# A change to a kernel

A Trainium2 kernel in raw Bass. Each change is traced through the code before it is run; then its result is given, and at the end why.

## The inputs

From the reference program:

~~~python
D_MODEL = 1024
BATCH = 1
SEQ = 512
DEPTH = 1
D_MIX = D_MODEL
D_ATTN = D_MIX // 2
N_ATTN_HEADS = 8
HEAD_DIM = D_ATTN // N_ATTN_HEADS
D_CONV = D_MIX - D_ATTN
CONV_WIDTH = 31
Q_BLOCK = 128
D_IN_PROJ = 3 * D_ATTN + N_ATTN_HEADS + 2 * D_CONV
N_KEYS = 128
N_EXPERTS = N_KEYS * N_KEYS
PEER_HEADS = 8
PEER_QUERY_DIM = 256
PEER_HALF = PEER_QUERY_DIM // 2
PEER_TOPK = 16
PEER_CHUNK = 128
D_PLE = 256
EPS = 1e-6
LN_EPS = 1e-5
kernel_name = "hymba_fox_conformer_peer_layer"
_drawn_inputs = setup_inputs
def setup_inputs(seed: int = 0) -> dict:
    key = jax.random.key(seed)
    ks = jax.random.split(key, 24)
    f32 = jnp.float32
    nrm = lambda k, shape, sc: jax.random.normal(k, shape, f32) * sc
    gain = lambda k, shape: 1.0 + 0.05 * jax.random.normal(k, shape, f32)
    L = DEPTH
    return {
        "x": nrm(ks[0], (BATCH, SEQ, D_MODEL), 1.0),
        "p": nrm(ks[1], (DEPTH, BATCH, SEQ, D_PLE), 1.0),
        "ln_mix": gain(ks[2], (L, D_MODEL)),
        "w_in": nrm(ks[3], (L, D_MODEL, D_IN_PROJ), D_MODEL ** -0.5),
        "b_fgate": 2.0 + 0.5 * jax.random.normal(ks[4], (L, N_ATTN_HEADS), f32),
        "q_norm": gain(ks[5], (L, HEAD_DIM)),
        "k_norm": gain(ks[6], (L, HEAD_DIM)),
        "conv_w": nrm(ks[7], (L, CONV_WIDTH, 1, D_CONV), CONV_WIDTH ** -0.5),
        "conv_b": nrm(ks[8], (L, D_CONV), 0.02),
        "conv_ln_g": gain(ks[9], (L, D_CONV)),
        "conv_ln_b": nrm(ks[10], (L, D_CONV), 0.02),
        "attn_out_norm": gain(ks[11], (L, D_ATTN)),
        "conv_out_norm": gain(ks[12], (L, D_CONV)),
        "w_out": nrm(ks[13], (L, D_MIX, D_MODEL), D_MIX ** -0.5),
        "ln_ffn": gain(ks[14], (L, D_MODEL)),
        "w_peer_q": nrm(ks[15], (L, D_MODEL, PEER_HEADS * PEER_QUERY_DIM), D_MODEL ** -0.5),
        "sub_keys1": nrm(ks[16], (L, N_KEYS, PEER_HALF), PEER_HALF ** -0.5),
        "sub_keys2": nrm(ks[17], (L, N_KEYS, PEER_HALF), PEER_HALF ** -0.5),
        "expert_u": nrm(ks[18], (L, N_EXPERTS, D_MODEL), D_MODEL ** -0.5),
        "expert_v": nrm(ks[19], (L, N_EXPERTS, D_MODEL), PEER_HEADS ** -0.5),
        "ln_pl": gain(ks[20], (L, D_MODEL)),
        "w_pl_gate": nrm(ks[21], (L, D_MODEL, D_MODEL), D_MODEL ** -0.5),
        "w_pl_proj": nrm(ks[22], (L, D_PLE, D_MODEL), D_PLE ** -0.5),
    }
def setup_inputs(seed=0):
    import zlib
    import numpy as np
    out = dict(_drawn_inputs(seed))
    spreads = {}
    factors = {'conv_ln_b': 3.472, 'ln_pl': 8.0}
    for name, (base, spread) in spreads.items():
        noise = np.random.default_rng([zlib.crc32(name.encode()), seed]).standard_normal(out[name].shape)
        drawn = base * np.exp(spread * noise) if base else spread * noise
        out[name] = __import__('jax').numpy.asarray(drawn.astype(out[name].dtype))
    for name, factor in factors.items():
        out[name] = (out[name] * factor).astype(out[name].dtype)
    return out
~~~

## The kernel

This version passes the check below. Parts that the changes do not touch are left out, as marked.

~~~python
from contextlib import ExitStack
import concourse.bass as bass
from concourse import mybir
from concourse.alu_op_type import AluOpType as ALU
F32, F32R, BF16, U32 = mybir.dt.float32, mybir.dt.float32r, mybir.dt.bfloat16, mybir.dt.uint32
ACT = mybir.ActivationFunctionType
AX = mybir.AxisListType
P = 128
D = 1024
S = 512
TT = S // P
KC = D // P
DA = 512
CC = DA // P
H = 8
DH = DA // H
# ... lines 17 to 19 left out
NK = 128
PLE = 256
EPS, LN_EPS = 1e-6, 1e-5
NEG = -1e38
PROJ = 0
GLU = PROJ + PLE // P
FG = GLU + 2 * CC
QK = FG + 1
VV = QK + 2 * CC
WO = VV + CC
PQ = WO + KC
EU = PQ + 2 * PH
EV = EU + NK
GA = EV + NK
END = GA + KC
# ... lines 35 to 40 stand in the diff
GW = GT * CHUNK
UT = 4
UNITS = P // UT
UCHUNK = CHUNK // UT
URING = 4
C_LNMIX, C_LNFFN, C_LNPL, C_YG = 0, KC, 2 * KC, 3 * KC
C_QN = 4 * KC
C_KN = C_QN + 1
C_BF = C_KN + 1
C_CB = C_BF + 1
C_CW = C_CB + CC
C_END = C_CW + CC * CW
N_CONSTS = 26
def slot(s):
    return s % RING
def hybrid_layer(nc, x, pT, stream, cols, rows, keysT, out, act_dram, gate_dram):
    ctx = ExitStack()
    with ctx:
# ... lines 59 to 62 left out
        xs = sb("xs", [P, TT, D])
        pp = sb("pp", [P, TT, D])
        raw = sb("raw", [P, RING, D])
        whi = sb("whi", [P, RING, D], F32R)
        wlo = sb("wlo", [P, RING, D], F32R)
        ahi = sb("ahi", [P, KC, S], F32R)
        alo = sb("alo", [P, KC, S], F32R)
# ... lines 70 to 81 left out
        ps = ctx.enter_context(nc.psum_tensor("ps", [P, 8, S], F32))
# ... lines 83 to 105 left out
        with ExitStack() as only_projection:
# ... lines 107 to 109 left out
            p_hi = ob("p_hi", [P, PLE // P, S], F32R)
            p_lo = ob("p_lo", [P, PLE // P, S], F32R)
# ... lines 112 to 174 left out
        chi = sb("chi", [P, 4, S], F32R)
        clo = sb("clo", [P, 4, S], F32R)
# ... lines 177 to 184 left out
        hi_done, lo_done = sem("hi_done"), sem("lo_done")
        mm_done = sem("mm_done")
        rows_done = sem("rows_done")
        p_hi_done, p_lo_done = sem("p_hi_done"), sem("p_lo_done")
        pp_act, pp_dve = sem("pp_act"), sem("pp_dve")
        NORMS = ("x", "y", "h1", "h2")
# ... lines 191 to 210 left out
        h1_done, h2_done = sem("h1_done"), sem("h2_done")
# ... lines 212 to 222 left out
        cf_done, chi_done, clo_done = sem("cf_done"), sem("chi_done"), sem("clo_done")
        sg_done, sgp_pre, ov_done = sem("sg_done"), sem("sgp_pre"), sem("ov_done")
        out_done = [sem(f"out_done{i}") for i in range(4)]
        def wait(e, sm, value, g=None, per=STEP):
            e.wait_ge(sm, value if g is None else g * per + value)
        def turn(n, g, per=STEP):
            return n if g is None else g * per + n
        def split_hi(act, s, g=None):
            if s >= END:
                return
            wait(act, w_in[slot(s)], 16 * (s // RING + 1), g, 16 * STEP // RING)
            if s >= RING:
                wait(act, mm_done, s - RING + 1, g)
            act.activation(whi[:, slot(s)], raw[:, slot(s)], ACT.Copy).then_inc(hi_done, 1)
        def split_lo(dve, s, g=None):
            if s >= END:
                return
            wait(dve, hi_done, s + 1, g)
            dve.tensor_tensor(wlo[:, slot(s)], raw[:, slot(s)], whi[:, slot(s)], ALU.subtract).then_inc(lo_done, 1)
        def u_tile(pe, s, bank, g=None):
            wait(pe, lo_done, s + 1, g)
            wh = whi[:, slot(s)].rearrange("p (k c) -> p k c", k=KC)
            wl = wlo[:, slot(s)].rearrange("p (k c) -> p k c", k=KC)
            for k in range(KC):
                pe.matmul(ps[:, bank], wl[:, k], ahi[:, k], start=(k == 0), stop=False)
# ... lines 248 to 269 stand in the diff
            if name == "y":
                return (att, yc)[g][:, t]
            return xs[:, t]
        def groups(name):
            return 2 if name == "y" else 1
        def width(name):
            return D // groups(name)
        squares = {n: 0 for n in NORMS}
        def norm_act_squares(act, name, t, gs=None):
            n = NORMS.index(name)
            for g in range(groups(name)) if gs is None else gs:
                half = squares[name] % groups(name)
                if squares[name] >= groups(name):
                    act.wait_ge(sq_done[name], squares[name] - groups(name) + 1)
                squares[name] += 1
                act.activation(junk[:, half * width(name):(half + 1) * width(name)], norm_src(name, t, g),
                               ACT.Square, accum_out=ss[:, n, t, g:g + 1]).then_inc(sq_done[name], 1)
        def norm_act_root(act, name, t):
            n, G = NORMS.index(name), groups(name)
            act.wait_ge(ms_done[name], t + 1)
            act.activation(sd[:, n, t, :G], ms[:, n, t, :G], ACT.Sqrt).then_inc(sd_done[name], 1)
        def norm_dve_mean(dve, name, t):
            n, G = NORMS.index(name), groups(name)
            dve.wait_ge(sq_done[name], G * (TT if name == "y" else t + 1))
            dve.tensor_scalar(ms[:, n, t, :G], ss[:, n, t, :G], 1.0 / width(name), EPS, ALU.mult,
                              ALU.add).then_inc(ms_done[name], 1)
        def norm_dve_diag(dve, name, t):
            n, G = NORMS.index(name), groups(name)
            dve.wait_ge(sd_done[name], t + 1)
            dve.reciprocal(rs[:, n, t, :G], sd[:, n, t, :G]).then_inc(rs_done[name], 1)
            dve.wait_ge(rs_done[name], t + 1)
            for g in range(G):
                dve.tensor_scalar(diag[:, t, g], ident[:], rs[:, n, t, g:g + 1], None,
                                  ALU.mult).then_inc(diag_done[name], 1)
        def norm_pe(pe, name, pair):
            G = groups(name)
            for i in range(2):
                t = 2 * pair + i
                pe.wait_ge(diag_done[name], G * (t + 1))
                for b in range(4):
                    for c in range(2):
                        k = 2 * b + c
                        g, col = (k // 4, k % 4) if G == 2 else (0, k)
                        last = pe.matmul(ps[:, 4 * pair + b, (2 * c + i) * P:(2 * c + i + 1) * P],
                                         norm_src(name, t, g)[:, col * P:(col + 1) * P], diag[:, t, g],
                                         start=True, stop=True)
                    if i == 1:
                        last.then_inc(tr_done[name], 1)
        GAIN = {"x": C_LNMIX, "y": C_YG, "h1": C_LNFFN, "h2": C_LNPL}
        def norm_dst(buf, t, b):
            return buf[:, 4 * b:4 * b + 4, t * P:(t + 1) * P]
        def norm_part(n, c):
            pair, b = n // 4, n % 4
            return 2 * b + c, slice(2 * c * P, 2 * (c + 1) * P), slice(2 * pair * P, 2 * (pair + 1) * P)
        def norm_act_hi(act, name, n):
            act.wait_ge(tr_done[name], n + 1)
            for c in range(2):
                k, part, tok = norm_part(n, c)
                last = act.activation(ahi[:, k, tok], ps[:, n, part], ACT.Copy,
                                      scale=colc[:, GAIN[name] + k:GAIN[name] + k + 1])
            last.then_inc(nhi_done[name], 1)
        def norm_dve_lo(dve, name, n):
            dve.wait_ge(nhi_done[name], n + 1)
            for c in range(2):
                k, part, tok = norm_part(n, c)
                last = dve.scalar_tensor_tensor(alo[:, k, tok], ps[:, n, part],
                                                colc[:, GAIN[name] + k:GAIN[name] + k + 1], ahi[:, k, tok],
                                                ALU.mult, ALU.subtract)
# ... lines 338 to 362 stand in the diff
        def units(j):
            return [(j - 4) * 4 + i for i in range(4)] if 4 <= j < 4 + UNITS // 4 else []
        block = ctx.enter_context(nc.Block())
        @block.sync
        def _(sp):
            def load(s, g=None):
                if s >= END:
                    return
                if s >= RING:
                    wait(sp, lo_done, s - RING + 1, g)
                sp.dma_start(raw[:, slot(s)], stream[turn(s, g)]).then_inc(w_in[slot(s)], 16)
            sp.dma_start(p_raw[:], pT).then_inc(p_in, 16)
            load(0)
            load(1)
            for t in range(TT):
                sp.dma_start(xs[:, t], x[t * P:(t + 1) * P, :]).then_inc(x_in[t], 16)
            sp.dma_start(colc[:], cols).then_inc(col_in, 16)
            sp.dma_start(lnrows[:], rows).then_inc(row_in, 16)
            for s in range(2, EU):
                load(s)
                if s == WO + 3:
# ... lines 384 to 388 left out
            def load_group(n, g=None):
                b = n % 2
                if g is None:
# ... lines 392 to 397 left out
            for s in range(EV, EV + RING - 1):
# ... lines 399 to 406 left out
            load(EV + RING - 1)
            for i in range(RING):
                sp.wait_ge(h_stored[i], 16 * NK // RING)
            with sp.Fori(0, NK // STEP - 1) as g:
                for j in range(STEP):
                    load(EV + RING + j, g)
# ... lines 413 to 415 left out
            for s in range(EV + NK - STEP + RING, END):
                load(s)
                m = s - EV - RING
# ... lines 419 to 421 left out
            for n in range(2 * TT):
                t, half = n // 2, n % 2
                sp.wait_ge(ov_done, n + 1)
                sp.dma_start(out[t * P:(t + 1) * P, half * S:(half + 1) * S], ov[:, n % 4]).then_inc(out_done[n % 4], 16)
# ... lines 426 to 467 left out
        def _(act):
            def v_copy(n):
                act.wait_ge(v_tr, n + 1)
                act.activation(vt[:, :, n * P:(n + 1) * P], ps[:, 4 + n % 2].rearrange("p (t c) -> p t c", t=TT),
                               ACT.Copy).then_inc(vt_done, 1)
            act.wait_ge(p_in, 16)
            act.activation(p_hi[:], p_raw[:], ACT.Copy).then_inc(p_hi_done, 1)
            for s in range(2):
                split_hi(act, s)
            for t in range(TT):
                act.wait_ge(x_in[t], 16)
                norm_act_squares(act, "x", t)
            for t in range(TT):
# ... lines 481 to 489 stand in the diff
            for n in range(2 * TT):
                norm_act_hi(act, "x", n)
            act.wait_ge(consts, N_CONSTS)
            for s in range(GLU, WO):
                split_hi(act, s + LEAD)
                if s < FG:
                    if (s - GLU) % 2 == 0:
                        c = (s - GLU) // 2
                        act.wait_ge(mm_done, s + 1)
                        if c >= 2:
                            act.wait_ge(glu_done, c - 1)
                        act.activation(sig[:, c % 2], ps[:, 0], ACT.Sigmoid).then_inc(sig_done, 1)
                elif s == FG:
                    act.wait_ge(mm_done, s + 1)
# ... lines 504 to 511 left out
                elif s < VV:
                    n = s - QK
                    act.wait_ge(mm_done, s + 1)
# ... lines 515 to 517 left out
                    act.activation(qk[:, n], ps[:, s % 2], ACT.Copy).then_inc(qkraw_done, 1)
                else:
# ... lines 520 to 524 left out
                    act.wait_ge(mm_done, s + 1)
                    if n >= 2:
                        act.wait_ge(v_tr, n - 1)
                    act.activation(vT[:, n % 2], ps[:, s % 2], ACT.Copy).then_inc(vT_done, 1)
# ... lines 529 to 531 left out
            for i in range(len(HEADS) + 1):
# ... lines 533 to 549 left out
                if i >= 1:
# ... lines 551 to 555 left out
                    act.activation(pT_sb[:, (i - 1) % 2, :n], ps[:, 4 + (i - 1) % 2, :n],
                                   ACT.Copy).then_inc(pT_done, 1)
                if i == len(HEADS) - 2:
                    act.wait_ge(att_done, 2 * (TT - 1))
                    for t in range(TT - 1):
                        norm_act_squares(act, "y", t, [0])
            act.activation(warm[:], epsc[:, 0:1], ACT.Sqrt)
            for t in range(TT):
                act.wait_ge(yc_done, t + 1)
                norm_act_squares(act, "y", t, [1])
            act.wait_ge(att_done, 2 * TT)
            norm_act_squares(act, "y", TT - 1, [0])
            for t in range(TT):
                norm_act_root(act, "y", t)
            act.wait_ge(mm_done, WO)
# ... lines 571 to 578 stand in the diff
                    split_hi(act, s + LEAD)
                    act.wait_ge(mm_done, s + 1)
                    if n >= 2:
                        act.wait_ge(sc_mm, n - 1)
                    act.activation(qp[:, n % 2], ps[:, s % 2], ACT.Copy).then_inc(u_free, 1)
                if n >= 1:
                    act.wait_ge(sc_mm, n)
                    act.activation(sc[:, :, (n - 1) * NK:n * NK],
                                   ps[:, 2 + (n - 1) % 2].rearrange("p (t k) -> p t k", t=TT),
                                   ACT.Copy).then_inc(sc_done, 1)
            def gelu(n, g=None):
                wait(act, mm_done, EU + n + 1, g)
                if n >= RING:
                    wait(act, h_stored[n % RING], 16 * (n // RING), g, 16 * STEP // RING)
# ... lines 593 to 595 left out
            def routing_turn(it, g=None):
                if it >= 1:
                    wait(act, st_used, it, g, 1)
                act.activation(st[:], sc[:, turn(it, g, 1)].rearrange("p (h k) -> p h k", k=NK),
                               ACT.Copy).then_inc(st_done, 1)
                for j in range(STEP):
                    split_hi(act, EU + it * STEP + j + LEAD, g)
# ... lines 603 to 609 left out
            def gate_turn(it, g=None):
                for j in range(STEP):
                    if j == 1:
# ... lines 613 to 615 left out
                        act.activation(egs[:], egb[:, turn(it, g, 1)], ACT.Copy).then_inc(egs_done, 1)
                    split_hi(act, EU + (TT + it) * STEP + j + LEAD, g)
                    gelu((TT + it) * STEP + j, g)
                    if j == 2:
# ... lines 620 to 622 left out
                        act.activation(egT[:], ps[:, 6, 0:3 * P].rearrange("p (n t) -> p n t", n=3),
                                       ACT.Copy).then_inc(egT_done, 1)
                    for u in units(j):
# ... lines 626 to 630 left out
                        tok = (u % UCHUNK) * UT
                        act.activation(gst[:, buf, :, tok:tok + UT].rearrange("p e t -> p t e"),
                                       ps[:, 2 + u % 4].rearrange("p (t e) -> p t e", t=UT),
                                       ACT.Copy).then_inc(g_out, 1)
                        if u % UCHUNK == UCHUNK - 1:
                            wait(act, g_out, k + 1, g, UNITS)
                            act.dma_start(gate_dram[turn(k // UCHUNK, g, P // CHUNK)],
                                          gst[:, buf].rearrange("p e t -> p (e t)")).then_inc(g_stored[buf], 16)
            gate_turn(0)
            with act.Fori(0, TT - 1) as g:
                gate_turn(1, g)
            def coef_hi(m, g=None):
                if m >= NK:
                    return
                wait(act, cf_done, m + 1, g)
                if m >= 4:
                    wait(act, mm_done, EV + m - 3, g)
# ... lines 648 to 654 stand in the diff
            for m in range(CLEAD):
                coef_hi(m)
            expert_v_turn(0)
            with act.Fori(0, NK // STEP - 2) as g:
# ... lines 659 to 664 stand in the diff
            for n in range(2 * TT):
                wait_rows(act, END - 1, n // 2)
                if n >= 2:
                    act.wait_ge(ov_done, n - 1)
                act.activation(sg[:, n % 2], ps[:, n], ACT.Sigmoid).then_inc(sg_done, 1)
        @block.vector
        def _(dve):
            dve.wait_ge(p_hi_done, 1)
            dve.tensor_tensor(p_lo[:], p_raw[:], p_hi[:], ALU.subtract).then_inc(p_lo_done, 1)
            for s in range(2):
                split_lo(dve, s)
            for t in range(TT):
                norm_dve_mean(dve, "x", t)
            dve.wait_ge(consts, N_CONSTS)
            for t in range(TT):
# ... lines 680 to 688 stand in the diff
            dve.tensor_scalar(qgain[:], colc[:, C_QN:C_QN + 1], DH ** -0.5, None, ALU.mult).then_inc(qgain_done, 1)
            for n in range(2 * TT):
                norm_dve_lo(dve, "x", n)
            conv = [0]
            def conv_taps(count, channels):
                for _ in range(count):
                    n = conv[0]
                    if n >= channels * CW:
                        return
                    conv[0] += 1
                    c, w = n // CW, n % CW
                    src = glu[:, c, w:w + S]
                    tap = colc[:, C_CW + c * CW + w:C_CW + c * CW + w + 1]
                    if w == 0:
                        dve.wait_ge(glu_done, c + 1)
                        dve.tensor_scalar(cy[:, c], src, tap, colc[:, C_CB + c:C_CB + c + 1], ALU.mult,
                                          ALU.add).then_inc(conv_done, 1)
                    else:
                        dve.wait_ge(conv_done, n)
                        dve.scalar_tensor_tensor(cy[:, c], src, tap, cy[:, c], ALU.mult,
                                                 ALU.add).then_inc(conv_done, 1)
# ... lines 710 to 726 left out
            for s in range(GLU, WO):
                split_lo(dve, s + LEAD)
                if s < FG and (s - GLU) % 2 == 1:
                    c = (s - GLU) // 2
                    dve.wait_ge(mm_done, s + 1)
                    dve.wait_ge(sig_done, c + 1)
                    dve.tensor_tensor(glu[:, c, CW - 1:], ps[:, 1], sig[:, c % 2], ALU.mult).then_inc(glu_done, 1)
                if s == FG + 1:
# ... lines 735 to 740 left out
                    dve.tensor_tensor_scan(negf[:, 0], fz[:, 2], fz[:, 2], 0.0, ALU.add,
# ... lines 742 to 749 left out
                if s > GLU + 1:
                    conv_taps(5 if s < VV else 3, max(0, min(CC, (s - GLU) // 2)))
            for n in range(2 * CC):
                qk_norm(n)
            def heads_out(q, b):
                k, hs = 2 * q + b, slice(q * H + 4 * b, q * H + 4 * b + 4)
# ... lines 756 to 770 left out
            def ln_scale(t):
# ... lines 772 to 779 left out
                dve.tensor_tensor(yc[:, t], yc[:, t], lnrows[:, 1], ALU.add).then_inc(ln_out, 1)
# ... lines 781 to 783 left out
            for i in range(len(HEADS) + 2):
# ... lines 785 to 791 left out
                    heads_out((i - 2) // H, (i - 2) // 4 % 2)
                if i < LN_AT:
                    conv_taps(CC * CW if i == LN_AT - 1 else 2, CC)
                elif i < LN_AT + TT:
                    ln_center(i - LN_AT)
                elif LN_AT + 5 <= i < LN_AT + 5 + TT:
                    ln_scale(i - LN_AT - 5)
                elif i in (LN_AT + 9, LN_AT + 10):
                    for t in (0, 1) if i == LN_AT + 9 else (2, 3):
                        swish(t)
            for t in range(TT):
                norm_dve_mean(dve, "y", t)
            for t in range(TT):
                norm_dve_diag(dve, "y", t)
# ... lines 806 to 813 stand in the diff
            def routing_turn(it, g=None):
                n = [0]
                def step(ins):
                    n[0] += 1
                    ins.then_inc(rt_a, 1)
                    return n[0]
                def need(k):
                    dve.wait_ge(rt_a, k)
                def top16(top_at, idx_at, src, rest):
                    k = [step(dve.max(top_at(r)[:, 0:8], src(r))) for r in range(len(rest))]
                    need(k[-1])
                    k = [step(dve.match_replace(rest[r], top_at(r)[:, 0:8], src(r), NEG)) for r in range(len(rest))]
                    for r in range(len(rest)):
# ... lines 827 to 830 left out
                    for r in range(len(rest)):
                        last = step(dve.max_index(idx_at(r)[:, 8:16], top_at(r)[:, 8:16], rest[r]))
                    return last
                def candidates(h0):
                    shape = [P, PH // 2, TOP, TOP]
                    return step(dve.tensor_tensor(
                        cand[:], v16[:, h0:h0 + 4, 0].unsqueeze(3).broadcast_to(shape),
                        v16[:, h0:h0 + 4, 1].unsqueeze(2).broadcast_to(shape), ALU.add))
                def resolve(h0):
                    hs = slice(h0, h0 + 4)
# ... lines 841 to 845 left out
                    for half in range(2):
                        need(k)
                        k = step(dve.tensor_tensor(
                            eq[:], abf[:, half, hs].unsqueeze(3).broadcast_to(shape),
                            iota[:, 0:TOP].unsqueeze(1).unsqueeze(1).broadcast_to(shape), ALU.is_equal))
                        need(k)
                        k = step(dve.tensor_tensor(
                            eq[:], eq[:], i16f[:, hs, half].unsqueeze(2).broadcast_to(shape), ALU.mult))
                        need(k)
                        k = step(dve.tensor_reduce(
                            egk[:, half, h0 * TOP:(h0 + 4) * TOP].rearrange("p (h j) -> p h j", h=4), eq[:],
                            AX.X, ALU.add))
# ... lines 858 to 861 left out
                for j in range(STEP):
                    split_lo(dve, EU + it * STEP + j + LEAD, g)
                    if j < PH:
                        last = top16(lambda r: v16[:, j, r], lambda r: i16[:, j, r], lambda r: st[:, 2 * j + r],
                                     [st2[:, 0], st2[:, 1]])
                        if j == PH - 1:
                            need(last)
                            dve.tensor_copy(i16f[:], i16[:]).then_inc(st_used, 1)
                    else:
# ... lines 871 to 875 left out
                        last = top16(lambda r: vs[:, h], lambda r: ic[:, h],
                                     lambda r: cand[:, h % 4].rearrange("p a b -> p (a b)"), [cand2[:]])
                        if h == PH - 1:
                            need(last)
                            dve.tensor_tensor(vd[:], vs[:], vs[:, :, 0:1].broadcast_to([P, PH, TOP]),
                                              ALU.subtract).then_inc(vd_done, 1)
                        if h % 4 == 3:
                            need(last)
                            last = resolve(h - 3)
                wait(dve, vexp_done, it + 1, g, 1)
                k = step(dve.tensor_reduce(vsum[:], vd[:], AX.X, ALU.add))
# ... lines 887 to 913 left out
            def one_hot_rows(u, it, g):
                k = UNITS * it + u
                tok = slice(UT * u, UT * (u + 1))
# ... lines 917 to 919 left out
                dve.tensor_tensor(eq1[:, k % 2], iota4[:], key_t[:, 0, tok].unsqueeze(1).broadcast_to(shape),
# ... lines 921 to 923 left out
                dve.tensor_tensor(oh2[:, u % URING], iota4[:], key_t[:, 1, tok].unsqueeze(1).broadcast_to(shape),
                                  ALU.is_equal)
                wait(dve, eq1_done, k + 1, g, UNITS)
                dve.tensor_tensor(oh1[:, u % URING], eq1[:, k % 2].unsqueeze(1).broadcast_to([P, 3, NK, UT]),
                                  gate_t[:, :, tok].unsqueeze(2).broadcast_to([P, 3, NK, UT]),
                                  ALU.mult).then_inc(oh_done, 1)
            def gate_turn(it, g=None):
                for j in range(STEP):
                    split_lo(dve, EU + (TT + it) * STEP + j + LEAD, g)
# ... lines 933 to 943 left out
            def coef_make(m, g=None):
                if m >= NK:
                    return
                if m % GT == 0:
                    b, turns = (m // GT) % 2, STEP // GT // 2
                    wait(dve, hq_in[b], 16 * (m // GT // 2 + 1), g, 16 * turns)
                    wait(dve, gq_in[b], 16 * (m // GT // 2 + 1), g, 16 * turns)
                if m >= 2:
                    wait(dve, clo_done, m - 1, g)
                a, w = coef(m)
                dve.tensor_tensor(cf[:, m % 2].rearrange("p (c t) -> p c t", c=S // CHUNK), a, w,
                                  ALU.mult).then_inc(cf_done, 1)
            def coef_lo(m, g=None):
                if m >= NK:
                    return
                wait(dve, chi_done, m + 1, g)
# ... lines 960 to 966 stand in the diff
                dve.wait_ge(g_stored[b], 16 * S // CHUNK // 2)
            for m in range(CLEAD):
                coef_make(m)
                coef_lo(m)
            expert_v_turn(0)
            with dve.Fori(0, NK // STEP - 2) as g:
# ... lines 973 to 978 stand in the diff
                t, half = n // 2, n % 2
                part = slice(half * S, (half + 1) * S)
                dve.wait_ge(sg_done, n + 1)
                dve.tensor_tensor(sg[:, n % 2], sg[:, n % 2], pp[:, t, part], ALU.mult).then_inc(sgp_pre, 1)
                dve.wait_ge(sgp_pre, n + 1)
                if n >= 4:
                    dve.wait_ge(out_done[n % 4], 16 * (n // 4))
                dve.tensor_tensor(ov[:, n % 4], sg[:, n % 2], xs[:, t, part], ALU.add).then_inc(ov_done, 1)
# ... lines 987 to 997 stand in the diff
                pe.wait_ge(sqk_done, n + 1)
                pe.matmul(ps[0:2 * H, 2], blk[:, n], sq[:, n % 2], start=(n == 0),
                          stop=(n == 2 * CC - 1)).then_inc(qk_sum, 1)
            def qk_spread(n):
                pe.wait_ge(r3_done, 6)
                if n == 0:
                    pe.wait_ge(rt_done, 1)
                if n >= 4:
                    pe.wait_ge(qk_done, n - 3)
                pe.matmul(ps[:, QK_BANKS[n % 4]], selq[:, n], r3[:], start=True, stop=True).then_inc(qk_rms, 1)
            def v_transpose(n):
                pe.wait_ge(vT_done, n + 1)
                if n >= 2:
                    pe.wait_ge(vt_done, n - 1)
                for t in range(TT):
                    last = pe.transpose(ps[:, 4 + n % 2, t * P:(t + 1) * P], vT[:, n % 2, t * P:(t + 1) * P], ident[:])
                last.then_inc(v_tr, 1)
            def bank_wait(s):
                p = s - 2
                if p < GLU:
                    return
                if p < FG:
                    c = (p - GLU) // 2
                    pe.wait_ge(glu_done if (p - GLU) % 2 else sig_done, c + 1)
                elif p == FG:
                    pe.wait_ge(f_act, 1)
                elif p < VV:
# ... lines 1025 to 1027 left out
            for s in range(GLU, WO):
# ... lines 1029 to 1040 left out
            def att_logits(i):
                q, h = HEADS[i]
                n, rows_h = (q + 1) * P, slice((h % 2) * DH, (h % 2 + 1) * DH)
# ... lines 1044 to 1050 left out
            def att_transpose(i):
# ... lines 1052 to 1055 left out
                for k in range(q + 1):
                    last = pe.transpose(ps[:, 4 + i % 2, k * P:(k + 1) * P], pr[:, i % 3, k * P:(k + 1) * P], ident[:])
                last.then_inc(pT_tr, 1)
            def att_values(i):
# ... lines 1060 to 1063 left out
                for k in range(q + 1):
                    last = pe.matmul(ps[:, 6 + h // 4, h % 4 * DH:(h % 4 + 2) * DH],
                                     pT_sb[:, i % 2, k * P:(k + 1) * P], vt[:, k, h * DH:(h + 2) * DH],
                                     start=(k == 0), stop=(k == q))
                last.then_inc(o_done, 1)
# ... lines 1069 to 1071 left out
            for i in range(len(HEADS) + 2):
                if i < len(HEADS):
                    att_logits(i)
                if 1 <= i <= len(HEADS):
                    att_transpose(i - 1)
                if i >= 2:
                    att_values(i - 2)
                if LN_AT <= i < LN_AT + TT:
                    t = i - LN_AT
                    pe.wait_ge(conv_done, CC * CW)
                    if t >= 2:
                        pe.wait_ge(ln_sub, t - 1)
                    for c in range(CC):
                        last = pe.transpose(ps[:, t % 2, c * P:(c + 1) * P], cy[:, c, t * P:(t + 1) * P], ident[:])
                    last.then_inc(cy_tr, 1)
            pe.wait_ge(att_done, 2 * TT)
# ... lines 1088 to 1097 stand in the diff
                n = s - PQ
                if s < EU:
                    if n >= 2:
                        pe.wait_ge(u_free, n - 1)
                    u_tile(pe, s, s % 2)
                if n >= 1:
                    m = n - 1
                    pe.wait_ge(u_free, m + 1)
                    if m >= 2:
                        pe.wait_ge(sc_done, m - 1)
                    for t in range(TT):
                        last = pe.matmul(ps[:, 2 + m % 2, t * NK:(t + 1) * NK], qp[:, m % 2, t * P:(t + 1) * P],
                                         kT[:, m % 2], start=True, stop=True)
                    last.then_inc(sc_mm, 1)
# ... lines 1112 to 1117 left out
            def gate_turn(it, g=None):
                for j in range(STEP):
                    expert_u((TT + it) * STEP + j, g)
                    if j == 1:
# ... lines 1122 to 1124 left out
                        for i in range(3):
                            last = pe.transpose(ps[:, 6, i * P:(i + 1) * P], egs[:, i], ident[:])
                        last.then_inc(eg_tr, 1)
                    for u in units(j):
                        k = UNITS * it + u
                        wait(pe, oh_done, k + 1, g, UNITS)
                        if k >= 4:
                            wait(pe, g_out, k - 3, g, UNITS)
                        for t in range(UT):
                            for part in range(3):
                                last = pe.matmul(ps[:, 2 + u % 4, t * NK:(t + 1) * NK], oh2[:, u % URING, :, t],
                                                 oh1[:, u % URING, part, :, t], start=(part == 0), stop=(part == 2))
                        last.then_inc(g_mm, 1)
            gate_turn(0)
# ... lines 1139 to 1158 stand in the diff
    from concourse.bass_utils import run_bass_kernel_spmd as run
    a = {k: np.asarray(v) for k, v in inputs.items()}
    depth, batch = a["ln_mix"].shape[0], a["x"].shape[0]
    assert depth == 1 and batch == 1 and a["x"].shape[1:] == (S, D)
    def k_major(w):
        return w.reshape(KC, P, P).transpose(1, 0, 2).reshape(P, D)
    w_in = a["w_in"][0]
    at = 3 * DA + H
    col = lambda c0: k_major(w_in[:, c0:c0 + P])
    stream = np.zeros((END, P, D), np.float32)
    stream[PROJ:GLU] = a["w_pl_proj"][0].reshape(-1, P, D)
    for c in range(CC):
        stream[GLU + 2 * c] = col(at + DA + c * P)
        stream[GLU + 2 * c + 1] = col(at + c * P)
# ... lines 1173 to 1176 left out
    stream[WO:PQ] = a["w_out"][0].reshape(KC, P, D)
    for m in range(2 * PH):
        stream[PQ + m] = k_major(a["w_peer_q"][0][:, m * P:(m + 1) * P])
    stream[EU:EV] = a["expert_u"][0].reshape(NK, NK, KC, P).transpose(0, 3, 2, 1).reshape(NK, P, D)
    stream[EV:GA] = a["expert_v"][0].reshape(NK, NK, D)
    stream[GA:END] = a["w_pl_gate"][0].reshape(KC, P, D)
# ... lines 1183 to 1210 left out
~~~

## The check

Each version is built for the chip and then run in the instruction-level simulator with its race detector on. The run must end, and the outputs must be finite and agree with the reference within bounds. A version can fail by a data race, a semaphore race, a deadlock, NaN or inf, wrong values, a read of memory that it has not written, or a refusal by the build. The simulator fills memory that was never written with NaN and refuses most reads of bytes that still belong to an earlier tile.

## Change 1, to the kernel above

~~~diff
--- before.py
+++ after.py
@@ -35,6 +35,7 @@
 RING = 4
 LEAD = 3
 STEP = 16
+LAST = 3
 CLEAD = 2
 CHUNK = 32
 GT = 4
@@ -248,22 +249,40 @@
                 pe.matmul(ps[:, bank], wh[:, k], alo[:, k], start=False, stop=False)
                 last = pe.matmul(ps[:, bank], wh[:, k], ahi[:, k], start=False, stop=(k == KC - 1))
             last.then_inc(mm_done, 1)
-        def v_tile(pe, s, a_hi, a_lo, first, final, g=None):
+        def v_rows(pe, s, a_hi, a_lo, t, first, final):
+            tok = slice(t * P, (t + 1) * P)
+            for n, (a, w) in enumerate(((a_lo, whi), (a_hi, wlo), (a_hi, whi))):
+                for half in range(2):
+                    last = pe.matmul(ps[:, 2 * t + half], a[:, tok], w[:, slot(s), half * S:(half + 1) * S],
+                                     start=(first and n == 0), stop=(final and n == 2))
+            return last
+        def v_tile(pe, s, a_hi, a_lo, first, g=None):
             wait(pe, lo_done, s + 1, g)
             for t in ((1, 2, 3, 0) if s == EV and first else range(TT)):
                 if s == EV and first and t == 0:
                     pe.wait_ge(u_free, 2 * PH + NK)
-                tok = slice(t * P, (t + 1) * P)
-                for n, (a, w) in enumerate(((a_lo, whi), (a_hi, wlo), (a_hi, whi))):
-                    for half in range(2):
-                        last = pe.matmul(ps[:, 2 * t + half], a[:, tok], w[:, slot(s), half * S:(half + 1) * S],
-                                         start=(first and n == 0), stop=(final and n == 2))
-                if final and s >= WO and t < TT - 1:
-                    last.then_inc(rows_done, 1)
+                last = v_rows(pe, s, a_hi, a_lo, t, first, False)
             last.then_inc(mm_done, 1)
+        def v_last(pe, end, parts, ready=None, first=False, then_norm=None):
+            tiles = range(end - (2 if first else LAST), end)
+            for t in range(TT):
+                for s in tiles:
+                    if t == 0:
+                        pe.wait_ge(lo_done, s + 1)
+                        if ready:
+                            ready(s)
+                    last = v_rows(pe, s, *parts(s), t, first and s == tiles[0], s == end - 1)
+                    if t == TT - 1:
+                        last.then_inc(mm_done, 1)
+                    elif s == end - 1:
+                        last.then_inc(rows_done, 1)
+                if t == TT - 2 and then_norm:
+                    norm_pe(pe, then_norm, 0)
+        def deferred(s):
+            return s in (PQ + 1, PQ + 2, GA + 1, GA + 2)
         def wait_rows(e, s, t):
             if t < TT - 1:
-                e.wait_ge(rows_done, (TT - 1) * (PQ - 1, GA - 1, END - 1).index(s) + t + 1)
+                e.wait_ge(rows_done, (TT - 1) * (GLU - 1, PQ - 1, GA - 1, END - 1).index(s) + t + 1)
             else:
                 e.wait_ge(mm_done, s + 1)
         def norm_src(name, t, g):
@@ -338,25 +357,23 @@
             last.then_inc(nlo_done[name], 1)
         def norm_act(act, name, ready):
             act.activation(warm[:], epsc[:, 0:1], ACT.Sqrt)
-            for i in range(TT + 1):
-                if i >= 1:
-                    norm_act_root(act, name, i - 1)
-                if i < TT:
-                    act.wait_ge(ready, i + 1)
-                    norm_act_squares(act, name, i)
-            for n in range(2 * TT):
-                norm_act_hi(act, name, n)
+            for t in range(TT):
+                act.wait_ge(ready, t + 1)
+                norm_act_squares(act, name, t)
+                norm_act_root(act, name, t)
+                if t >= TT - 2:
+                    for n in range(4 * (t - TT + 2), 4 * (t - TT + 3)):
+                        norm_act_hi(act, name, n)
         def norm_dve(dve, name, s, ready):
-            for i in range(TT + 1):
-                if i < TT:
-                    wait_rows(dve, s, i)
-                    dve.tensor_tensor(xs[:, i].rearrange("p (b n) -> p b n", b=2), ps[:, 2 * i:2 * i + 2],
-                                      xs[:, i].rearrange("p (b n) -> p b n", b=2), ALU.add).then_inc(ready, 1)
-                if i >= 1:
-                    norm_dve_mean(dve, name, i - 1)
-                    norm_dve_diag(dve, name, i - 1)
-            for n in range(2 * TT):
-                norm_dve_lo(dve, name, n)
+            for t in range(TT):
+                wait_rows(dve, s, t)
+                dve.tensor_tensor(xs[:, t].rearrange("p (b n) -> p b n", b=2), ps[:, 2 * t:2 * t + 2],
+                                  xs[:, t].rearrange("p (b n) -> p b n", b=2), ALU.add).then_inc(ready, 1)
+                norm_dve_mean(dve, name, t)
+                norm_dve_diag(dve, name, t)
+                if t >= TT - 2:
+                    for n in range(4 * (t - TT + 2), 4 * (t - TT + 3)):
+                        norm_dve_lo(dve, name, n)
         QK_BANKS = (2, 3, 6, 7)
         LN_AT = 20
         HEADS = [(q, h) for q in range(TT) for h in range(H)]
@@ -481,9 +498,9 @@
                 norm_act_root(act, "x", t)
             for s in range(2, RING):
                 split_hi(act, s)
-            act.wait_ge(mm_done, PROJ + 2)
-            for b in range(4):
-                act.activation(pp[:, b // 2, (b % 2) * S:(b % 2 + 1) * S], ps[:, b], ACT.Copy).then_inc(pp_act, 1)
+            for t in range(TT):
+                wait_rows(act, GLU - 1, t)
+                act.activation(pp[:, t, 0:S], ps[:, 2 * t], ACT.Copy).then_inc(pp_act, 1)
             for s in range(RING, GLU + LEAD):
                 split_hi(act, s)
             act.wait_ge(col_in, 16)
@@ -571,8 +588,11 @@
             for n in range(2 * TT):
                 norm_act_hi(act, "y", n)
             for s in range(WO, WO + KC):
-                split_hi(act, s + LEAD)
+                if not deferred(s + LEAD):
+                    split_hi(act, s + LEAD)
             norm_act(act, "h1", h1_done)
+            for s in (PQ + 1, PQ + 2):
+                split_hi(act, s)
             for s in range(PQ, EU + 1):
                 n = s - PQ
                 if s < EU:
@@ -648,7 +668,8 @@
                 act.activation(chi[:, m % 4], cf[:, m % 2], ACT.Copy).then_inc(chi_done, 1)
             def expert_v_turn(it, g=None):
                 for j in range(STEP):
-                    split_hi(act, EV + it * STEP + j + LEAD, g)
+                    if g is not None or not deferred(EV + it * STEP + j + LEAD):
+                        split_hi(act, EV + it * STEP + j + LEAD, g)
                     coef_hi(it * STEP + j + CLEAD, g)
             for b in range(2):
                 act.wait_ge(g_stored[b], 16 * S // CHUNK // 2)
@@ -659,6 +680,8 @@
                 expert_v_turn(1, g)
             expert_v_turn(NK // STEP - 1)
             norm_act(act, "h2", h2_done)
+            for s in (GA + 1, GA + 2):
+                split_hi(act, s)
             act.activation(warm[:], epsc[:, 0:1], ACT.Sigmoid)
             for s in range(GA, END):
                 split_hi(act, s + LEAD)
@@ -680,9 +703,9 @@
                 norm_dve_diag(dve, "x", t)
             for s in range(2, RING):
                 split_lo(dve, s)
-            dve.wait_ge(mm_done, PROJ + 2)
-            for b in range(4, 8):
-                dve.tensor_copy(pp[:, b // 2, (b % 2) * S:(b % 2 + 1) * S], ps[:, b]).then_inc(pp_dve, 1)
+            for t in range(TT):
+                wait_rows(dve, GLU - 1, t)
+                dve.tensor_copy(pp[:, t, S:], ps[:, 2 * t + 1]).then_inc(pp_dve, 1)
             for s in range(RING, GLU + LEAD):
                 split_lo(dve, s)
             dve.wait_ge(col_in, 16)
@@ -806,8 +829,11 @@
             for n in range(2 * TT):
                 norm_dve_lo(dve, "y", n)
             for s in range(WO, WO + KC):
-                split_lo(dve, s + LEAD)
+                if not deferred(s + LEAD):
+                    split_lo(dve, s + LEAD)
             norm_dve(dve, "h1", PQ - 1, h1_done)
+            for s in (PQ + 1, PQ + 2):
+                split_lo(dve, s)
             for s in range(PQ, EU):
                 split_lo(dve, s + LEAD)
             dve.wait_ge(sc_done, 2 * PH)
@@ -960,7 +986,8 @@
                 dve.tensor_tensor(clo[:, m % 4], cf[:, m % 2], chi[:, m % 4], ALU.subtract).then_inc(clo_done, 1)
             def expert_v_turn(it, g=None):
                 for j in range(STEP):
-                    split_lo(dve, EV + it * STEP + j + LEAD, g)
+                    if g is not None or not deferred(EV + it * STEP + j + LEAD):
+                        split_lo(dve, EV + it * STEP + j + LEAD, g)
                     coef_make(it * STEP + j + CLEAD, g)
                     coef_lo(it * STEP + j + CLEAD, g)
             for b in range(2):
@@ -973,6 +1000,8 @@
                 expert_v_turn(1, g)
             expert_v_turn(NK // STEP - 1)
             norm_dve(dve, "h2", GA - 1, h2_done)
+            for s in (GA + 1, GA + 2):
+                split_lo(dve, s)
             for s in range(GA, END):
                 split_lo(dve, s + LEAD)
             for n in range(2 * TT):
@@ -987,11 +1016,10 @@
         @block.tensor
         def _(pe):
             pe.wait_ge(p_lo_done, 1)
-            for s in range(PROJ, GLU):
-                v_tile(pe, s, p_hi[:, s - PROJ], p_lo[:, s - PROJ], s == PROJ, s == GLU - 1)
-            pe.wait_ge(pp_act, 4)
-            pe.wait_ge(pp_dve, 4)
+            v_last(pe, GLU, lambda s: (p_hi[:, s - PROJ], p_lo[:, s - PROJ]), first=True)
             for pair in range(TT // 2):
+                pe.wait_ge(pp_act, 2 * pair + 2)
+                pe.wait_ge(pp_dve, 2 * pair + 2)
                 norm_pe(pe, "x", pair)
             pe.wait_ge(nlo_done["x"], 2 * TT)
             def qk_squares(n):
@@ -1088,10 +1116,10 @@
             for pair in range(TT // 2):
                 norm_pe(pe, "y", pair)
             pe.wait_ge(nlo_done["y"], 2 * TT)
-            for s in range(WO, PQ):
-                v_tile(pe, s, ahi[:, s - WO], alo[:, s - WO], s == WO, s == PQ - 1)
-            for pair in range(TT // 2):
-                norm_pe(pe, "h1", pair)
+            for s in range(WO, PQ - LAST):
+                v_tile(pe, s, ahi[:, s - WO], alo[:, s - WO], s == WO)
+            v_last(pe, PQ, lambda s: (ahi[:, s - WO], alo[:, s - WO]), then_norm="h1")
+            norm_pe(pe, "h1", 1)
             pe.wait_ge(nlo_done["h1"], 2 * TT)
             pe.wait_ge(key_in, 16)
             for s in range(PQ, EU + 1):
@@ -1139,20 +1167,22 @@
             with pe.Fori(0, TT - 1) as g:
                 gate_turn(1, g)
             pe.wait_ge(g_out, UNITS * TT)
-            def expert_v_turn(it, g=None):
-                for j in range(STEP):
+            def expert_v_turn(it, g=None, tiles=STEP):
+                for j in range(tiles):
                     m = it * STEP + j
                     wait(pe, clo_done, m + 1, g)
-                    v_tile(pe, EV + m, chi[:, m % 4], clo[:, m % 4], m == 0, m == NK - 1, g)
+                    v_tile(pe, EV + m, chi[:, m % 4], clo[:, m % 4], m == 0, g)
             expert_v_turn(0)
             with pe.Fori(0, NK // STEP - 2) as g:
                 expert_v_turn(1, g)
-            expert_v_turn(NK // STEP - 1)
-            for pair in range(TT // 2):
-                norm_pe(pe, "h2", pair)
+            expert_v_turn(NK // STEP - 1, tiles=STEP - LAST)
+            v_last(pe, GA, lambda s: (chi[:, (s - EV) % 4], clo[:, (s - EV) % 4]),
+                   lambda s: pe.wait_ge(clo_done, s - EV + 1), then_norm="h2")
+            norm_pe(pe, "h2", 1)
             pe.wait_ge(nlo_done["h2"], 2 * TT)
-            for s in range(GA, END):
-                v_tile(pe, s, ahi[:, s - GA], alo[:, s - GA], s == GA, s == END - 1)
+            for s in range(GA, END - LAST):
+                v_tile(pe, s, ahi[:, s - GA], alo[:, s - GA], s == GA)
+            v_last(pe, END, lambda s: (ahi[:, s - GA], alo[:, s - GA]))
 def kernel(**inputs):
     import numpy as np
     import concourse.bacc as bacc
~~~

### Trace

1. Hunks in order.
- `LAST = 3` is added.
- `v_tile` is split into `v_rows` and `v_tile`. The new `v_last` runs the last tiles token-major, increments `rows_done` and `mm_done`, and calls `norm_pe(…, 0)` after t = 2. `deferred` is new, and `wait_rows` gains `GLU - 1`.
- `norm_act` and `norm_dve` interleave hi/lo: n = 0..3 at t = 2, n = 4..7 at t = 3. They touch `ahi`, `alo` and `ps`.
- The ACT `pp` copy reads even banks, one per t.
- ACT `split_hi` of PQ+1 and PQ+2 moves after norm "h1", and of GA+1 and GA+2 after norm "h2".
- The DVE `pp` copy reads odd banks.
- DVE `split_lo` gets the same deferrals.
- The PE projection goes through `v_last`, with `pp_act`/`pp_dve` waits per pair.
- The PE WO, EV and GA phases end in `v_last`.

2. Constants: PROJ 0, GLU 2, FG 10, QK 11, VV 19, WO 23, PQ 31. `PH` is left out, but PEER_HEADS = 8 gives EU 47, EV 175, GA 303 and END 311.

3. `rows_done` counts. Each `v_last` increments at t = 0, 1, 2 on `s == end - 1`, three per call. The calls in order are GLU, PQ, GA, END, giving 1–3, 4–6, 7–9 and 10–12. `wait_rows` waits for 3·index + t + 1, which matches. `mm_done` gets one increment per tile at t = 3, in tile order. For end = GLU with `first`, the tiles are 0 and 1, so `mm_done` reaches 2 = s + 1 for s = 1. The `mm_done` totals are unchanged.

4. Projection banks. Does a `pp` copy collide with PE? At t, PE writes banks 2t and 2t+1.
- ACT reads bank 2t and DVE reads bank 2t+1 after `wait_rows`, while PE is on banks 2t+2 and higher.
- `start` is set on `first and s == tiles[0]` with n == 0, once per bank.
- `norm_pe("x", 0)` writes banks 0–3 after `pp_act ≥ 2` and `pp_dve ≥ 2`, which covers banks 0, 2 and 1, 3. Pair 1 waits for 4.
- `split_hi(2)` and `split_hi(3)` have s < RING and do not wait on `mm_done`.

No cycle and no collision appear here.

5. Ring at WO. `v_last(PQ)` uses tiles 28, 29, 30 in slots 0, 1, 2.
- The ACT loop runs s + LEAD = 26..33. `split_hi(31)` waits for `mm_done ≥ 28`, which tile 27 in `v_tile` gives before `v_last`.
- Tiles 32 and 33 would wait for `mm_done` 29 and 30, which come only at t = 3, and those two are deferred.
- `hi_done` order stays 31, 32, 33, then 34 in the next loop.
- PE needs `lo_done ≥ 29..31`, all issued before `norm_dve`.

The ring holds.

6. Deadlock check of "h1". At t = 2, PE calls `norm_pe("h1", 0)`, which waits for `diag_done` 1 and 2.
- DVE t = 0 needs `rows_done` 4, then `sq_done` from ACT (which waits on `h1_done` 1), then `sd_done`. The chain has no loop, and t = 1 is the same.
- At t = 2, ACT calls `norm_act_hi(0..3)`, which needs `tr_done` 1..4 from `norm_pe(0)`. DVE lo needs `nhi_done`.
- `norm_pe(1)` needs the diag of t = 3, which follows `mm_done` 31.

Nothing waits backward.

7. PSUM in `norm_pe(0)`. It writes banks 0–3. DVE read those banks in the adds of t = 0 and t = 1.
- For i = 0 the loop covers b = 0..3, so it writes banks 2 and 3 after only `pe.wait_ge(diag_done[name], 1)`.
- Banks 2–3 hold the rows of token tile 1, which DVE reads in `dve.tensor_tensor(xs[:, t]…, ps[:, 2 * t:2 * t + 2], …)` at t = 1.
- In the old order the add of i = 1 came before `norm_dve_diag(0)`. Diag 0 then followed `sd_done`, and ACT issued `act.wait_ge(ready, i + 1)` in its loop.
- In the new order, diag 0 is issued before add 1, so `diag_done ≥ 1` says nothing about add 1.
- PE therefore writes banks 2–3 with `start=True` while no semaphore orders it against DVE's read. The path is: add 0, mean 0, diag 0, then PE starts, while DVE only then waits `rows_done` 5 and issues add 1.
- PE has finished t = 2 when it reaches this point. If it is waiting on diag 0, its matmuls start together with add 1. If DVE ran ahead, PE has still observed only `diag_done ≥ 1`.

The access is unordered on every schedule. Pair 1 has the same fault: i = 0 waits for diag of t = 2 and writes banks 6–7 against add 3, which DVE issues after lo 0..3. The Trainium skill, "PSUM — Partial Sum Buffer", states that two engines on one bank × quadrant at once collide and return wrong data.

8. `ahi`/`alo` at "h1". At t = 2, ACT runs `norm_act_hi(n = 0..3)` after `tr_done ≥ n + 1`.
- It writes `ahi[:, k, tok]` with k = 2b + c = 0..7 and tok = 0:256.
- PE's t = 3 rows then read `ahi[:, s - WO][:, 384:512]` for k = 5, 6, 7.
- The token ranges are disjoint.
- Earlier reads of tokens 0:256 precede `tr_done`. The Trainium skill, "TensorE: Matmul & The Clock Gate", states that matmuls complete in program order.

This one closes.

9. Banks during t = 3. PE writes banks 6–7, ACT and DVE read banks 0–3 ordered by `nhi_done`, and add 2 reads banks 4–5. These are disjoint.

10. EV end. Tiles 300–302 correspond to m = 125..127.
- `coef_hi(m)` waits for `mm_done ≥ EV + m − 3`. For m = 127 that is EV + 124, which tile m = 123 gives before `v_last`.
- The last turn's splits run to EV + 112 + 15 + 3 = GA + 2. `split_hi(GA)` waits for `mm_done ≥ 300`, which tile 299 gives. GA+1 and GA+2 are deferred.
- Norm "h2" carries the fault of step 7 again.

11. GA end. `v_last(END)` uses tiles 308–310 and splits stop at END. The sigmoid waits on `rows_done` 10–12 and then `mm_done` 311, reading bank n only after its token tile is done. No new tensors are allocated and no new operand kinds appear.

12. Weighing. The counts, the ring and the wait chains close, so no deadlock comes before norm "h1". The first fault met is step 7: `norm_pe("h1", 0)` overwrites banks 2–3 behind `diag_done ≥ 1`, while DVE's add for token tile 1 reads them with nothing ordering the two. The missing order is certain on every schedule, so the race detector is expected to report a data race on `ps`. Wrong values in `xs` would be only a later consequence.

Verdict before the run: it fails with a data race (chance of passing: 6 in 100).

### Result

The version failed with a data race.

~~~text
PsumBankConflict: PSUM bank conflict (core 0): PE WRITE(ps) and the earlier DVE READ(ps) both use PSUM bank 2, partitions 0-31, and nothing orders them: the earlier instruction is DVE instruction #328 and engine PE is only synchronized with DVE instructions through #327.
Prior Instruction I-3592 : DVE TensorTensor wait:S[rows_done]>=5 out=[dt.float32@xs_set+1024:[[4096, 128], [1, 1024]]] in=[dt.float32@ps_set+1024:[[4096, 128], [1, 1024]], dt.float32@xs_set+1024:[[4096, 128], [1, 1024]]] op=AluOpType.add  update:S[h1_done]++1
Current Instruction I-6665 :  PE Matmult out=[dt.float32@ps_set+1024:[[4096, 128], [1, 128]]] in=[dt.float32@diag_set:[[1024, 128], [1, 128]], dt.float32@xs_set+512:[[4096, 128], [1, 128]]] start_tensor_calc=True stop_tensor_calc=True tile_size=(128, 128) tile_position=(0, 0) 
~~~

## Trying a fix

Step 7 found this. PE Matmult I-6665 writes bank 2 after diag 0, DVE #327, while `rows_done` >= 5 add I-3592 is #328. Waiting in `norm_pe` for both diagonals of the pair orders both adds, and also covers pair 1 and "h2".

~~~diff
--- before.py
+++ after.py
@@ -323,7 +323,7 @@
         def norm_pe(pe, name, pair):
             G = groups(name)
+            pe.wait_ge(diag_done[name], G * (2 * pair + 2))
             for i in range(2):
                 t = 2 * pair + i
-                pe.wait_ge(diag_done[name], G * (t + 1))
                 for b in range(4):
                     for c in range(2):
~~~

The second diagonal of a pair follows its add on DVE, so PE writes the four banks only after both adds have read them. No cycle arises: diag 1 needs `rows_done` 5 and diag 3 needs `mm_done` 31, each incremented by PE before the respective `norm_pe`. For "y" the count becomes 4 and 8, as before at the end of each pair. A second fault in the deferred splits or left-out lines remains possible, but the recounted chains close. Chance of passing: 87 in 100.

The patched version passed the check.

The pass confirms that the early writes were the only fault that the check met. The patched version was not run on a chip. The patch cures the fault in both pairs and in both norms, but adds more order than needed: "x" and "y" wait too, and the matmuls of i = 0 no longer overlap the second tile's mean, root and diagonal. A wait on `h1_done` or `h2_done` would keep more overlap. The other hunks were not tested singly.

## Why change 1 failed

Two engines on one bank × quadrant need a semaphore between them; the Trainium skill, "PSUM — Partial Sum Buffer", gives the rule. Before the change the wait on `diag_done` together with DVE's program order supplied it: `norm_dve` issued add 1 before `norm_dve_diag` of tile 0, and add 3 before that of tile 2, so the unchanged `norm_pe` was safe. The new loop issues each diagonal before the next tile's add, so the same wait covers only the first add of a pair, while the matmuls of i = 0 write all four banks. A chip is exposed too (not run): where the two overlap or PE comes first, the read can be corrupted, or token tile 1's sums can be overwritten before they reach `xs`.

The trace in hindsight. The verdict before the run was right, and step 7 decided it. Its second finding, pair 1 against add 3, and the same fault in norm "h2" (step 10) were not reported, as the check stopped earlier; the patched version closes both with the same wait. Step 7's mention of ACT's `ready` wait in the old order is not what protected the banks: root 0 came before the wait for 2, so the DVE order did. Step 2 took the left-out `PH` as 8, and steps 10 and 11 rest on it. The patched version's pass supports, in the simulator, the counts, ring and wait chains of steps 3 to 6.

To carry over. When a change reorders one engine's loop, take each semaphore that another engine waits on and list which accesses to memory that the two engines share were issued before its increment in the old order and are issued after it in the new. Where the waiting engine's next instructions conflict with one of these, for PSUM by touching the same bank × quadrant, some wait or chain of waits must still order the two.
